# A change to a kernel

A Trainium2 kernel in raw Bass. Each change is traced through the code before it is run; then its result is given, and at the end why.

## The inputs

From the reference program:

~~~python
D_MODEL = 1024
BATCH = 1
SEQ = 512
DEPTH = 2
N_MIXERS = 3
D_FF = 2816
LN_EPS = 1e-5
ALPHA = (2 * DEPTH) ** 0.25
BETA = (8 * DEPTH) ** -0.25
GRID_W = 64
NA_HEADS = 16
NA_HEAD_DIM = D_MODEL // NA_HEADS
NA_ROWS = 8
NA_COLS = 16
NA_QB = 16
HGRN_HEAD_DIM = 128
HGRN_HEADS = D_MODEL // HGRN_HEAD_DIM
HGRN_CHUNK = 64
S5_GROUP_CH = 16
S5_STATE = 64
S5_GROUPS = D_MODEL // S5_GROUP_CH
S5_GROUP_BLOCK = 16
N_NA_LAYERS = (DEPTH + N_MIXERS - 1) // N_MIXERS
N_HGRN_LAYERS = (DEPTH + N_MIXERS - 2) // N_MIXERS
N_S5_LAYERS = (DEPTH + N_MIXERS - 3) // N_MIXERS
kernel_name = 'hybrid_na_hgrn2_s5_macaron_deepnorm_encoder'
_drawn_inputs = setup_inputs
def setup_inputs(seed: int = 0) -> dict:
    key = jax.random.key(seed)
    ks = jax.random.split(key, 24)
    d = D_MODEL
    def nrm(k, shape, s):
        return jax.random.normal(k, shape, jnp.float32) * s
    s5_shape = (N_S5_LAYERS, 2, S5_GROUPS, S5_STATE)
    n_idx = jnp.arange(S5_STATE, dtype=jnp.float32)
    return {
        'x': nrm(ks[0], (BATCH, SEQ, d), 1.0),
        'c': nrm(ks[1], (BATCH, d), 1.0),
        'ada_w': nrm(ks[2], (DEPTH, d, 9 * d), d ** -0.5),
        'ada_b': nrm(ks[3], (DEPTH, 9 * d), 0.01),
        'ln_g': 1.0 + nrm(ks[4], (DEPTH, 3, d), 0.01),
        'ln_b': nrm(ks[5], (DEPTH, 3, d), 0.01),
        'ffn_w_in': nrm(ks[6], (DEPTH, 2, d, 2 * D_FF), d ** -0.5),
        'ffn_w_out': nrm(ks[7], (DEPTH, 2, D_FF, d), BETA * D_FF ** -0.5),
        'na_w_qkv': nrm(ks[8], (N_NA_LAYERS, d, 3 * d), d ** -0.5),
        'na_rpb': nrm(ks[9], (N_NA_LAYERS, NA_HEADS, 2 * NA_ROWS - 1, 2 * NA_COLS - 1), 0.1),
        'na_w_out': nrm(ks[10], (N_NA_LAYERS, d, d), BETA * d ** -0.5),
        'hgrn_w_in': nrm(ks[11], (N_HGRN_LAYERS, d, 5 * d), d ** -0.5),
        'hgrn_lb_logits': nrm(ks[12], (2, DEPTH, d), 0.1),
        'hgrn_norm_g': 1.0 + nrm(ks[13], (N_HGRN_LAYERS, d), 0.01),
        'hgrn_w_out': nrm(ks[14], (N_HGRN_LAYERS, d, d), BETA * d ** -0.5),
        's5_a_re': -0.5 + nrm(ks[15], s5_shape, 0.01),
        's5_a_im': math.pi * n_idx + nrm(ks[16], s5_shape, 0.01),
        's5_log_dt': jax.random.uniform(ks[17], (N_S5_LAYERS, 2, S5_GROUPS), jnp.float32, math.log(1e-3), math.log(1e-1)),
        's5_b_re': nrm(ks[18], (N_S5_LAYERS, S5_GROUPS, S5_STATE, S5_GROUP_CH), (2 * S5_GROUP_CH) ** -0.5),
        's5_b_im': nrm(ks[19], (N_S5_LAYERS, S5_GROUPS, S5_STATE, S5_GROUP_CH), (2 * S5_GROUP_CH) ** -0.5),
        's5_c_re': nrm(ks[20], (N_S5_LAYERS, S5_GROUPS, S5_GROUP_CH, S5_STATE), S5_STATE ** -0.5),
        's5_c_im': nrm(ks[21], (N_S5_LAYERS, S5_GROUPS, S5_GROUP_CH, S5_STATE), S5_STATE ** -0.5),
        's5_d': nrm(ks[22], (N_S5_LAYERS, d), 1.0),
        's5_w_out': nrm(ks[23], (N_S5_LAYERS, d, 2 * d), BETA * d ** -0.5),
    }
def setup_inputs(seed=0):
    import zlib
    import numpy as np
    out = dict(_drawn_inputs(seed))
    spreads = {}
    factors = {'ada_b': 7.337, 'na_rpb': 8.0, 'hgrn_lb_logits': 8.0, 'hgrn_norm_g': 8.0}
    for name, (base, spread) in spreads.items():
        noise = np.random.default_rng([zlib.crc32(name.encode()), seed]).standard_normal(out[name].shape)
        drawn = base * np.exp(spread * noise) if base else spread * noise
        out[name] = jnp.asarray(drawn.astype(out[name].dtype))
    for name, factor in factors.items():
        out[name] = (out[name] * factor).astype(out[name].dtype)
    return out
~~~

## The kernel

This version passes the check below. Parts that the changes do not touch are left out, as marked.

~~~python
from contextlib import ExitStack
import concourse.bass as bass
from concourse import mybir
class Phase:
    def __init__(self, kind, iters, body, kt, ffn=None, layer=None, sub=None, half=None, tile0=0, mixer=None, last=False,
                 per_tile=1, ln=None):
        self.kind, self.iters, self.body, self.kt = kind, iters, body, kt
        self.ffn, self.layer, self.sub, self.half, self.tile0 = ffn, layer, sub, half, tile0
        self.mixer, self.last, self.per_tile, self.ln = mixer, last, per_tile, ln
        self.ada = None
class AdaRide:
    def __init__(self, n, ride0, layer, half0, start=0):
        self.n, self.ride0, self.layer, self.half0, self.start = n, ride0, layer, half0, start
P = 128
# ... lines 15 to 22 left out
D = 1024
# ... lines 24 to 26 left out
LAYERS = 2
MODS = 9
EPS = 1e-5
ALPHA = (2 * LAYERS) ** 0.25
# ... lines 31 to 59 left out
HM = D // 2
HT = HM // P
ROW_GROUP = P // HT
ROW_BANK = 6
MAX_RIDES = 6
# ... lines 65 to 70 left out
class Semaphores:
    def __init__(self, sem):
# ... lines 73 to 79 left out
        self.g_ready = sem("g_ready")
# ... lines 81 to 115 left out
        self.rows_copied = sem("rows_copied")
        self.rows_turned = sem("rows_turned")
        self.mods_taken = sem("mods_taken")
        self.fin_in = sem("fin_in")
# ... lines 120 to 177 left out
        self.hrstd_done = sem("hrstd_done")
        self.n1_done = sem("n1_done")
        self.n2_done = sem("n2_done")
        self.hhi_done = sem("hhi_done")
        self.ho_ready = sem("ho_ready")
        self.hconst = sem("hconst")
        self.am_zero = sem("am_zero")
        self.w_loaded = [sem(f"w_loaded{s}") for s in range(5)]
        self.boot_loaded = [sem(f"boot_loaded{s}") for s in range(8)]
        self.ada_loaded = [sem(f"ada_loaded{s}") for s in range(4)]
        self.tab_loaded = [sem(f"tab_loaded{s}") for s in range(2)]
def plan_phases():
    phases = []
    def add(**k):
        phases.append(Phase(**k))
    for ffn in range(4):
        layer, sub = ffn // 2, ffn % 2
        for half, pairs in enumerate(HALF_PAIRS):
            add(kind="in", ffn=ffn, layer=layer, sub=sub, half=half, iters=pairs // 2, body=4, kt=KT, tile0=half * HALF_PAIRS[0])
            add(kind="out", ffn=ffn, layer=layer, sub=sub, half=half, iters=KT // 2, body=4, kt=pairs // 2, tile0=half * HALF_PAIRS[0],
                last=half == 1, per_tile=2, ln=[0, 2, 3, 5][ffn])
        if ffn == 0:
            add(kind="na", iters=NA_HEADS // 2, body=3, kt=KT)
            add(kind="out", ffn=None, mixer="na", iters=KT // 4, body=4, kt=KT, last=True, per_tile=1, ln=1)
        if ffn == 2:
# ... lines 203 to 209 stand in the diff
    assert half == [2 * MODS, 2 * MODS]
    unit = pair = otile = stat = 0
    uses, last_user = [0] * 5, [None] * 5
    for n, ph in enumerate(phases):
        ph.n = n
        ph.u0, ph.p0, ph.y0, ph.t0 = unit, pair, otile, stat
        ph.uses, ph.last_user = list(uses), list(last_user)
        for s in range(ph.body):
            uses[s] += ph.iters
            last_user[s] = unit + (ph.iters - 1) * ph.body + s
        unit += ph.iters * ph.body
        if ph.kind == "in":
            pair += 2 * ph.iters
        if ph.kind == "out":
            otile += KT
            if ph.last:
                stat += KT - 1
    phases[-1].units = unit
    return phases
def build(nc, x_in, c_in, ada_w, ada_b, ln_g, ln_b, ffn_w_in, ffn_w_out, na_w_qkv, na_rpb, na_w_out,
          hgrn_w_in, hgrn_lb_logits, hgrn_norm_g, hgrn_w_out, out):
    phases = plan_phases()
    ctx = ExitStack()
    with ctx:
        def sb(name, shape, dt=F32, where=ctx):
            return where.enter_context(nc.sbuf_tensor(name, shape, dt))
# ... lines 236 to 257 left out
        mods = sb("mods", [P, LAYERS, MODS, KT])
# ... lines 259 to 273 left out
        with reg:
# ... lines 275 to 278 left out
            ada_raw = [sb(f"ada_raw{i}", [P, 2, HM], where=reg) for i in range(4)]
            acc = sb("acc", [P, D], where=reg)
            acc_out = sb("acc_out", [P, D], where=reg)
            mod_rows = sb("mod_rows", [P, MAX_RIDES * P], where=reg)
# ... lines 283 to 334 left out
        def last_gain(h):
            return s_tmp[h % 2][:]
        def last_shift(h):
            return g32[h % 2][:]
        def out_half(h):
            return x_tok[:, h // 2, (h % 2) * HM:(h % 2 + 1) * HM]
# ... lines 341 to 343 left out
        S = Semaphores(lambda name: ctx.enter_context(nc.semaphore(name)))
# ... lines 345 to 351 left out
        ada = ada_w.rearrange("l (k p) n -> l k p n", p=P)
        def unit_of(ph, i, s):
            return ph.u0 + ph.body * i + s
        def source(ph, i, s):
            if ph.kind == "in":
                col = (ph.tile0 + s // 2) * P + (F if s % 2 else 0)
                return win[ph.layer, ph.sub, :, :, bass.ds(i * (2 * P) + col, P)]
# ... lines 359 to 362 left out
            if ph.ffn is None:
# ... lines 364 to 366 left out
            return wout[ph.layer, ph.sub, :, k0:k0 + ph.kt, bass.ds(i * (2 * P) + (s // 2) * P, P)]
        def slot_free(eng, sem, ph, i, s):
            if isinstance(i, int) and i == 0:
                if ph.last_user[s] is not None:
# ... lines 371 to 375 left out
        def drive(eng, convert, finish, end, after, ride=None, tail=None, gather=None):
            for n, ph in enumerate(phases):
                def steps(i):
                    for s in range(ph.body):
                        convert(ph, i, s)
                        finish(ph, i - 1, s)
                        if ride is not None and ph.ada is not None:
# ... lines 383 to 391 left out
                if ph.ada is not None and ph.ada.start == 1:
                    steps(1)
                    first = 2
                if ph.mixer is not None:
# ... lines 396 to 399 left out
                nxt = phases[n + 1] if n + 1 < len(phases) else None
                if tail is not None and ph.mixer is not None:
                    tail(ph, nxt)
                for s in range(0 if tail is not None and ph.mixer is not None else max(ph.body, 4)):
                    if nxt is not None and s < min(nxt.body, 4) and not (ph.last and s == 3):
# ... lines 405 to 407 left out
                    if ride is not None and ph.ada is not None and s == 2:
                        gather(ph, ph.iters - 1)
                    if ride is not None and nxt is not None and nxt.ada is not None and nxt.ada.start == 0 and s < 4:
# ... lines 411 to 413 left out
                if nxt is not None and nxt.body == 5:
# ... lines 415 to 419 left out
        def g_base(ph):
            return phases[ph.n - 1].p0
        @block.sync
        def _(sp):
            def load(ph, i, s):
                slot_free(sp, S.w_lo_done, ph, i, s)
                if ph.kind == "hg" and s == 4 and isinstance(i, int):
                    sp.wait_ge(S.unit_done, ph.u0)
                sp.dma_start(raw[s][:, 0:ph.kt, :], source(ph, i, s)).then_inc(S.w_loaded[s], 16)
            def ada_loads(ph, i, s):
                ride = i + ph.ada.ride0
                if not (isinstance(ride, int) and ride == 0):
                    if s == 3:
                        sp.wait_ge(S.acc_out_ready, ride + BOOT_Q)
                    else:
                        sp.wait_ge(S.ada_step, (ride - 1) * (KT - 1) + (BOOT_STEPS + 2 * s + 2))
                sp.dma_start(ada_raw[s][:], ada[ph.ada.layer, 2 * s:2 * s + 2, :, bass.ds((i + ph.ada.half0) * HM, HM)].rearrange("k p n -> p k n")
                             ).then_inc(S.ada_loaded[s], 16)
            def tab_loads(i):
                for hp in range(2):
                    if not isinstance(i, int):
                        sp.wait_ge(S.bias_done, i * 2 + hp - 1)
                    sp.dma_start(tab[hp][:].rearrange("p a b -> p (a b)"),
                                 bass.AP(tensor=table, offset=i * (2 * (RPB_R + 1) * TAB_C) + hp * (RPB_R + 1) * TAB_C,
                                         ap=[[1, QB], [TAB_C, ROWS], [1, ROWS * TAB_C]])).then_inc(S.tab_loaded[hp], 16)
            def boot_load(q, row):
                k0, k1 = BOOT_K0[q], BOOT_K0[q + 1]
                src = ada[0, row, :, 0:2 * D].rearrange("p (m c) -> p m c", m=2)[:, :, k0 * P:k1 * P]
                if q == 0:
                    b, dst = row, boot[row][:]
                else:
                    b = (q - 1) * 4 + row // 2
                    dst = boot[b][:, (row % 2) * HM:(row % 2 + 1) * HM]
                    if row == 0 and q == 1:
                        sp.wait_ge(S.ada_step, 4)
                    elif row == 0:
                        sp.wait_ge(S.acc_out_ready, 1)
                sp.dma_start(dst.rearrange("p (m c) -> p m c", m=2), src).then_inc(S.boot_loaded[b], 16)
            def x_load(h):
                c = slice(h * HM, (h + 1) * HM)
                sp.dma_start(x_tok[:, :, c], x_in[0, :, c].rearrange("(t p) d -> p t d", p=P)).then_inc(S.x_loaded[h], 16)
            sp.dma_start(vrow[40:48, 2, :], c_in.rearrange("b (r p) -> (b r) p", p=P)).then_inc(S.c_in, 16)
            sp.dma_start(vrow[0:8, 2, :], hgrn_norm_g.rearrange("l (r p) -> (l r) p", p=P)).then_inc(S.c_in, 16)
            sp.dma_start(vrow[8:40, 2, :], hgrn_lb_logits.rearrange("a l (r p) -> (a l r) p", p=P)).then_inc(S.c_in, 16)
            for row in range(4):
                boot_load(0, row)
            x_load(0)
            sp.dma_start(vrow[0:72, 0, :], ada_b[0].rearrange("(r p) -> r p", p=P)).then_inc(S.small_in, 16)
            sp.dma_start(vrow[0:72, 1, :], ada_b[1].rearrange("(r p) -> r p", p=P)).then_inc(S.small_in, 16)
            sp.dma_start(vrow[72:120, 0, :], ln_g.rearrange("l s (r p) -> (l s r) p", p=P)).then_inc(S.small_in, 16)
            sp.dma_start(vrow[72:120, 1, :], ln_b.rearrange("l s (r p) -> (l s r) p", p=P)).then_inc(S.small_in, 16)
            for row in range(4, 8):
                boot_load(0, row)
            load(phases[0], 0, 0)
            load(phases[0], 0, 1)
            x_load(1)
            for row in range(8):
                boot_load(1, row)
            load(phases[0], 0, 2)
            load(phases[0], 0, 3)
            for row in range(8):
# ... lines 481 to 488 stand in the diff
                if ph.kind == "na":
# ... lines 490 to 495 stand in the diff
                        if ph.ada is not None:
                            ada_loads(ph, i, s)
                    if ph.kind == "na":
                        tab_loads(i)
                nxt = phases[n + 1] if n + 1 < len(phases) else None
                for s in range(4):
                    if nxt is not None and s < nxt.body:
                        load(nxt, 0, s)
                    if nxt is not None and nxt.ada is not None and nxt.ada.start == 0:
# ... lines 505 to 516 stand in the diff
            sp.wait_ge(S.out_done, 16 * 8)
        @block.scalar
        def _(act):
            def convert(ph, i, s):
                act.wait_ge(S.w_loaded[s], lot(ph, i, s))
                slot_free(act, S.unit_done, ph, i, s)
                nc.scalar.activation(w_hi[s][:, 0:ph.kt, :], raw[s][:, 0:ph.kt, :], ACT.Copy).then_inc(S.w_hi_done, 1)
            def finish(ph, i, s):
                if ph.kind == "in" and s % 2 == 1:
                    pair = ph.p0 + s // 2 + i * 2
                    act.wait_ge(S.unit_done, unit_of(ph, i, s) + 1)
                    act.wait_ge(S.pair_free, pair + 1)
                    nc.scalar.activation(s_tmp[s // 2][:], ps[:, s - 1, :], ACT.Silu).then_inc(S.silu_done, 1)
                if ph.kind == "out" and ph.last and s % ph.per_tile == ph.per_tile - 1:
                    j = s // ph.per_tile
                    tile = i * (ph.body // ph.per_tile) + j
                    act.wait_ge(S.y_read, tile + ph.y0 + 3)
                    act.wait_ge(S.qsum_done, tile + ph.t0 + 2)
                    nc.scalar.activation(sq[:], x[:, bass.ds(tile, 1)], ACT.Square).then_inc(S.sq_done, 1)
                if ph.kind == "out" and ph.last and s == 2 and isinstance(i, int) and i == ph.iters - 1:
                    nc.scalar.activation(warm[:], one[:], ACT.Sqrt)
                if ph.kind == "na":
                    if s == 0:
                        act.wait_ge(S.unit_done, unit_of(ph, i, s) + 1)
                        if not (isinstance(i, int) and i == 0):
                            act.wait_ge(S.s_mm, i * 2)
# ... lines 543 to 670 left out
            def after(ph, nxt):
# ... lines 672 to 674 left out
                if nxt is not None and nxt.body > 3:
# ... lines 676 to 710 left out
            convert(phases[0], 0, 0)
            convert(phases[0], 0, 1)
# ... lines 713 to 715 left out
            convert(phases[0], 0, 2)
            convert(phases[0], 0, 3)
# ... lines 718 to 721 left out
        def _(dve):
# ... lines 723 to 731 left out
            def finish(ph, i, s):
                if ph.kind == "in" and s % 2 == 1:
                    par = s // 2
                    pair = i * 2 + par + ph.p0
# ... lines 736 to 740 left out
                    nc.vector.tensor_tensor(g_lo[:, bass.ds(i * 2 + par, 1)], g32[par][:],
                                            g_hi[:, bass.ds(i * 2 + par, 1)].bitcast(F32), ALU.subtract).then_inc(S.g_ready, 1)
                if ph.kind == "out" and s % ph.per_tile == ph.per_tile - 1:
# ... lines 744 to 747 left out
                    bank = MIX_OUT_BANK[i][s] if ph.mixer is not None else 4 + j % 2
# ... lines 749 to 754 left out
                    else:
                        if ph.ffn is None:
# ... lines 757 to 761 left out
                        if ph.mixer is None:
# ... lines 763 to 766 left out
                if ph.kind == "na":
                    later = not (isinstance(i, int) and i == 0)
                    if s == 0 and later:
                        attend_0(i - 1)
                    if s == 1:
                        dve.wait_ge(S.unit_done, unit_of(ph, i, s) + 1)
                        if later:
                            dve.wait_ge(S.s_mm, i * 2)
                        nc.vector.tensor_copy(k_sb[:].rearrange("p a b -> p (a b)"), ps[:, 1, :]).then_inc(S.k_ready, 1)
                        if later:
                            attend_1(i - 1)
                    if s == 2:
                        add_bias(i, 0)
                        add_bias(i, 1)
                if ph.kind == "hg":
                    hgrn_step(i, s)
            def add_square(ph, tile):
                dve.wait_ge(S.zeroed, 2 * (ph.ln + 1))
                dve.wait_ge(S.qsum_done, tile + ph.t0 + 2)
                dve.wait_ge(S.sq_done, tile + ph.ln * KT + 1)
                nc.vector.tensor_tensor(qsum[:], qsum[:], sq[:], ALU.add).then_inc(S.qsum_done, 1)
            def mixer_tail(ph, nxt):
                last = ph.iters - 1
                finish(ph, last, 0)
                finish(ph, last, 1)
                convert(nxt, 0, 0)
# ... lines 793 to 805 stand in the diff
                dve.wait_ge(S.s_mm, head + 1)
                dve.wait_ge(S.bias_done, head + 1)
                if not (isinstance(j, int) and j == 0):
                    dve.wait_ge(S.pt_mm, head - 1)
                nc.vector.memset(gate[:, hp:hp + 1], 0.0)
                for cb in range(CB):
                    ins = nc.vector.tensor_tensor_reduce(
                        out=p_sb[hp][:, cb], in0=ps[:, SCORE_BANK[hp][cb // 2], (cb % 2) * KEYS:(cb % 2 + 1) * KEYS],
                        in1=bias[hp][:, VARIANT[cb]], scale=1.0, scalar=NEG, op0=ALU.add, op1=ALU.max,
                        accum_out=p_max[hp][:, cb:cb + 1])
                ins.then_inc(S.bias_add, 1)
                dve.wait_ge(S.bias_add, head + 1)
                nc.vector.tensor_scalar(p_neg[hp][:], p_max[hp][:], -1.0, None, ALU.mult).then_inc(S.neg_done, 1)
            def probabilities(j, hp):
                head = j * 2 + hp
                dve.wait_ge(S.exp_done, head + 1)
                nc.vector.reciprocal(p_inv[hp][:], p_sum[hp][:]).then_inc(S.inv_done, 1)
                dve.wait_ge(S.inv_done, head + 1)
                for cb in range(CB):
                    ins = nc.vector.tensor_scalar(p_sb[hp][:, cb], p_sb[hp][:, cb], p_inv[hp][:, cb:cb + 1], None, ALU.mult)
                ins.then_inc(S.p_ready, 1)
            def attended(j):
                dve.wait_ge(S.pv_mm, j * 2 + 2)
                nc.vector.tensor_copy(zt[0][:].rearrange("p (r c) -> p c r", r=ROWS),
                                      ps[:, 7, ::-1].rearrange("p (c r) -> p c r", r=ROWS)).then_inc(S.o_copied, 1)
                dve.wait_ge(S.o_copied, j + 1)
# ... lines 832 to 894 left out
            def decay(i, d):
# ... lines 896 to 905 left out
                nc.vector.tensor_tensor(lg[d][:].rearrange("p (c t) -> p c t", t=CH), b,
                                        b[:, :, ref:ref + 1].to_broadcast([P, NCH, CH]), ALU.subtract).then_inc(S.dd_done, 1)
# ... lines 908 to 918 left out
            def masked(j, d):
# ... lines 920 to 925 left out
                nc.vector.copy_predicated(am[d][:].rearrange("p (a b) -> p a b", b=P),
                                          tri[d][:].rearrange("p (a b) -> p a b", a=1).to_broadcast([P, T // P, P]),
                                          ps[:, product_bank(j, d), :].rearrange("p (a b) -> p a b", b=P)).then_inc(S.am_ready, 1)
            def states(j, d):
# ... lines 930 to 933 left out
                for m, ch in enumerate(order[:-1]):
# ... lines 935 to 953 left out
            def ada_steps(slot, steps, k, w, row, last, arrived, width=HM):
                dve.wait_ge(*arrived)
                if k == 0:
                    if not (isinstance(slot, int) and slot == 0):
                        dve.wait_ge(S.acc_out_ready, slot)
                    nc.vector.tensor_scalar(acc[:, 0:width], w, c_silu[:, row:row + 1], None, ALU.mult).then_inc(S.ada_step, 1)
                    return
                dve.wait_ge(S.ada_step, steps + k)
                if k < last:
                    nc.vector.scalar_tensor_tensor(out=acc[:, 0:width], in0=w, scalar=c_silu[:, row:row + 1], in1=acc[:, 0:width],
# ... lines 964 to 967 left out
                nc.vector.scalar_tensor_tensor(out=acc_out[:, 0:width], in0=w, scalar=c_silu[:, row:row + 1], in1=acc[:, 0:width],
                                               op0=ALU.mult, op1=ALU.add).then_inc(S.acc_out_ready, 1)
            def ride_ada(ph, i, s):
                ride = i + ph.ada.ride0
                for k in (2 * s, 2 * s + 1):
                    ada_steps(ride + BOOT_Q, ride * (KT - 1) + BOOT_STEPS, k, ada_raw[s][:, k % 2, :], k, KT - 1,
                              (S.ada_loaded[s], ride * 16 + 16))
            def boot_steps(q, rows):
                for k in rows:
                    if q == 0:
                        w, width, arrived = boot[k][:], D, (S.boot_loaded[k], 16)
                    else:
                        b = (q - 1) * 4 + k // 2
                        w, width, arrived = boot[b][:, (k % 2) * HM:(k % 2 + 1) * HM], HM, (S.boot_loaded[b], 48)
                    ada_steps(q, BOOT_BASE[q], k, w, k, BOOT_DVE[q] - 1, arrived, width)
            def copy_rows(ph, i):
                if isinstance(i, int) and i < ph.ada.start:
                    return
                dve.wait_ge(S.ada_reduced, i + ph.ada.ride0 + BOOT_Q + 1)
                nc.vector.tensor_copy(mod_rows[:, bass.ds(i * P, P)], ps[:, ROW_BANK, 0:P]).then_inc(S.rows_copied, 1)
            def take_mods(ph):
                n = ph.iters - ph.ada.start
                layer, h0 = ph.ada.layer, ph.ada.half0 + ph.ada.start
                c0, c1 = h0 * HT, (h0 + n) * HT
                at = ROW_BANK * 512
                dve.wait_ge(S.rows_turned, ph.ada.n + 1)
                nc.vector.tensor_tensor(mods[:, layer].rearrange("p a b -> p (a b)")[:, c0:c1].rearrange("p (i c) -> p i c", c=HT),
                                        flat[:, at:at + n * P].rearrange("p (i c r) -> p i c r", c=HT, r=ROW_GROUP)[:, :, :, 0],
                                        vec[:, layer, c0:c1].rearrange("p (i c) -> p i c", c=HT), ALU.add).then_inc(S.mods_taken, 1)
                dve.wait_ge(S.mods_taken, ph.ada.n + 1)
# ... lines 998 to 1000 left out
                col(nc.vector.tensor_tensor(mods[:, 0, 0:2, c], ps[:, 7, 0:2 * KT].rearrange("p (m k) -> p m k", k=KT)[:, :, c],
                                            vec[:, 0, 0:2 * KT].rearrange("p (m k) -> p m k", k=KT)[:, :, c], ALU.add))
                col(nc.vector.tensor_scalar(A[:, 0, c], mods[:, 0, 1, c], 1.0, 1.0 / ALPHA, ALU.add, ALU.mult))
                nc.vector.tensor_copy(B[:, 0, c], mods[:, 0, 0, c]).then_inc(S.norm_done, BOOT_K0[q + 1] - BOOT_K0[q])
            def columns(n, layer, sub):
                g = vec[:, 0, 72 + (n - 1) * KT:72 + n * KT]
                b = vec[:, 1, 72 + (n - 1) * KT:72 + n * KT]
                sc = mods[:, layer, 3 * sub + 1]
                sh = mods[:, layer, 3 * sub]
                t = small[:, 2, 0:KT]
                col(nc.vector.tensor_scalar(t, sc, 1.0, None, ALU.add))
                col(nc.vector.tensor_tensor(A[:, n], g, t, ALU.mult))
                col(nc.vector.tensor_tensor(t, b, t, ALU.mult))
                col(nc.vector.tensor_tensor(B[:, n], t, sh, ALU.add))
            def scale(n, layer, sub):
                col(nc.vector.tensor_scalar(M[:, n], mods[:, layer, 3 * sub + 2], 1.0 if sub == 1 else 0.5, None, ALU.mult))
            def low_parts(n, k):
                dve.wait_ge(S.h32_done, n * KT + k + 1)
                nc.vector.tensor_tensor(h_lo[:, k, :], h32[k % 2][:], h_hi[:, k, :].bitcast(F32), ALU.subtract).then_inc(S.h_ready, 1)
            def after(ph, nxt):
                if ph.ada is not None:
                    take_mods(ph)
                    if ph.n == 0:
                        scale(0, 0, 0)
                    if ph.n == 2:
                        columns(1, 0, 1)
# ... lines 1027 to 1033 stand in the diff
                        columns(4, 1, 1)
                        scale(4, 1, 1)
                    if ph.n == 11:
                        columns(5, 1, 2)
                        scale(5, 1, 2)
                if ph.kind != "out" or not ph.last:
                    return
                n = ph.ln
                def centre(k):
                    nc.vector.tensor_tensor(x[:, k, :], x[:, k, :], ps[:, 6, :], ALU.subtract).then_inc(S.cent_done, 1)
                def normalise(k):
                    if k < DVE_CENTRED:
                        dve.wait_ge(S.cent_done, DVE_CENTRED * n + k + 1)
                    else:
                        dve.wait_ge(S.pool_cent_done, (KT - DVE_CENTRED) * n + k - DVE_CENTRED + 1)
                    nc.vector.tensor_tensor(x[:, k, :], x[:, k, :], ps[:, 7, :], ALU.mult).then_inc(S.norm_done, 1)
                blocks = T // P
                dve.wait_ge(S.stat_done, 2 * n + 1)
                nc.vector.tensor_copy(tok[:, 0], ps[:, 6, 0:blocks]).then_inc(S.mean_taken, 1)
                dve.wait_ge(S.mean_taken, n + 1)
                nc.vector.tensor_tensor(tok[:, 1], tok[:, 0], tok[:, 0], ALU.mult).then_inc(S.tok_done, 1)
                dve.wait_ge(S.tok_done, 2 * n + 1)
                dve.wait_ge(S.stat_done, 2 * n + 2)
                nc.vector.scalar_tensor_tensor(out=tok[:, 2], in0=ps[:, 7, 0:blocks], scalar=EPS, in1=tok[:, 1],
                                               op0=ALU.add, op1=ALU.subtract).then_inc(S.tok_done, 1)
                dve.wait_ge(S.tok_done, 2 * n + 2)
# ... lines 1060 to 1070 left out
                for k in range(1, DVE_CENTRED):
                    centre(k)
                    normalise(k)
                if nxt is not None and nxt.body > 3:
                    convert(nxt, 0, 3)
                for k in range(DVE_CENTRED, KT):
                    normalise(k)
                    low_parts(n + 1, k - DVE_CENTRED)
                for k in range(KT - DVE_CENTRED, KT - 2):
                    low_parts(n + 1, k)
                low_parts(n + 1, KT - 2)
                low_parts(n + 1, KT - 1)
            def finished():
                dve.wait_ge(S.rstd_done, NLN)
                nc.vector.scalar_tensor_tensor(out=tok[:, 1], in0=tok[:, 0], scalar=-1.0, in1=tok[:, 3],
                                               op0=ALU.mult, op1=ALU.mult).then_inc(S.shift_done, 1)
                dve.wait_ge(S.fin_in, 16 * 4)
                for m, h in enumerate(FIN_DVE):
                    dve.wait_ge(S.fin_mm, FIN_TURNED[h])
                    nc.vector.scalar_tensor_tensor(out=out_half(h), in0=ps[:, FIN_BANK[h], :], scalar=tok[:, 0, h // 2:h // 2 + 1],
                                                   in1=last_gain(h), op0=ALU.subtract, op1=ALU.mult).then_inc(S.fin_centred, 1)
                    dve.wait_ge(S.fin_centred, m + 1)
                    nc.vector.scalar_tensor_tensor(out=out_half(h), in0=out_half(h), scalar=tok[:, 3, h // 2:h // 2 + 1],
                                                   in1=last_shift(h), op0=ALU.mult, op1=ALU.add).then_inc(S.fin_ready[h], 1)
                h = FIN_LAST
                dve.wait_ge(S.fin_ready[h], 1)
# ... lines 1097 to 1102 stand in the diff
            nc.vector.tensor_copy(vec[:, 2, 0:48], ps[:, 6, 2 * P:2 * P + 48]).then_inc(S.vec_done, 1)
            dve.wait_ge(S.vec_done, 1)
            for dr in range(2):
                l0 = vec[:, 2, 8 + dr * 16:16 + dr * 16]
                l1 = vec[:, 2, 16 + dr * 16:24 + dr * 16]
                mx = small[:, 2, 0:KT]
                col(nc.vector.tensor_tensor(mx, l0, l1, ALU.max))
                col(nc.vector.tensor_tensor(small[:, 0, dr * KT:(dr + 1) * KT], l0, mx, ALU.subtract))
                lb_in = nc.vector.tensor_tensor(small[:, 1, dr * KT:(dr + 1) * KT], l1, mx, ALU.subtract)
                if dr == 0:
                    col(lb_in)
            lb_in.then_inc(S.lb_act, 1)
            dve.wait_ge(S.silu_c, 1)
            boot_steps(0, range(8))
            dve.wait_ge(S.vec_mm, 2)
            for t in range(2):
                ins = nc.vector.tensor_copy(vec[:, t, 0:120], ps[:, 6, t * P:t * P + 120])
            ins.then_inc(S.vec_done, 1)
            dve.wait_ge(S.vec_done, 2)
            dve.wait_ge(S.lb_act, 2)
            col(nc.vector.tensor_tensor(small[:, 2], small[:, 0], small[:, 1], ALU.add))
            col(nc.vector.reciprocal(small[:, 3], small[:, 2]))
            col(nc.vector.tensor_tensor(lb[:].rearrange("p a b -> p (a b)"), small[:, 1], small[:, 3], ALU.mult))
            col(nc.vector.tensor_scalar(lb1[:], lb[:], -1.0, 1.0, ALU.mult, ALU.add))
            convert(phases[0], 0, 0)
            boot_columns(0)
            convert(phases[0], 0, 1)
            low_parts(0, 0)
            low_parts(0, 1)
            boot_steps(1, range(0, 4))
            low_parts(0, 2)
            low_parts(0, 3)
            boot_steps(1, range(4, 7))
            convert(phases[0], 0, 2)
            boot_columns(1)
            convert(phases[0], 0, 3)
            boot_steps(2, range(0, 4))
            low_parts(0, 4)
            low_parts(0, 5)
            boot_steps(2, range(4, 7))
            col(nc.vector.tensor_scalar(AG[:], vec[:, 0, 72:120].rearrange("p (a b) -> p a b", b=KT), ALPHA, None, ALU.mult))
            col(nc.vector.tensor_scalar(AB[:], vec[:, 1, 72:120].rearrange("p (a b) -> p a b", b=KT), ALPHA, None, ALU.mult))
            col(nc.vector.tensor_copy(AG[:, NLN - 1], vec[:, 0, 112:120]))
            col(nc.vector.tensor_copy(AB[:, NLN - 1], vec[:, 1, 112:120]))
# ... lines 1147 to 1154 stand in the diff
            nc.gpsimd.memset(ident[:], 0.0).then_inc(S.hconst, 1)
            pool.wait_ge(S.hconst, 1)
            nc.gpsimd.affine_select(out=ident[:], in_=ident[:], compare_op=ALU.not_equal, fill=1.0, base=0,
                                    pattern=[[-1, P]], channel_multiplier=1).then_inc(S.const_done, 1)
            nc.gpsimd.memset(zsum[:], 0.0).then_inc(S.tab_zero, 1)
            def restart_sums(n):
                if n > 0:
                    pool.wait_ge(S.stat_done, 2 * n)
                    if n == 4:
                        pool.wait_ge(S.inter_mm, 2 * HEADS)
                else:
                    pool.wait_ge(S.tab_init, 16)
                nc.gpsimd.memset(zsum[:], 0.0).then_inc(S.zeroed, 1)
                nc.gpsimd.memset(qsum[:], 0.0).then_inc(S.zeroed, 1)
                pool.wait_ge(S.zeroed, 2 * (n + 1))
            def next_residual(n):
                for k in range(KT):
                    pool.wait_ge(S.h32_done, (n + 1) * KT + k + 1)
                    nc.gpsimd.tensor_scalar(x[:, k, :], x[:, k, :], AG[:, n, k:k + 1], AB[:, n, k:k + 1],
                                            ALU.mult, ALU.add).then_inc(S.x_ready, 1)
            def centre(ph):
                n = ph.ln
                pool.wait_ge(S.y_read, ph.y0 + KT + 2)
                pool.wait_ge(S.mean_copied, n + 1)
                for k in range(DVE_CENTRED, KT):
                    nc.gpsimd.tensor_tensor(x[:, k, :], x[:, k, :], mean[:], ALU.subtract).then_inc(S.pool_cent_done, 1)
# ... lines 1181 to 1185 left out
            def last_gains():
                pool.wait_ge(S.fin_in, 16 * 4)
                for m, h in enumerate(FIN_ACT):
                    pool.wait_ge(S.fin_scaled, m + 1)
                    nc.gpsimd.tensor_tensor(out_half(h), out_half(h), last_gain(h), ALU.mult).then_inc(S.fin_ready[h] if h == FIN_LAST else S.pool_cent_done, 1)
                    if h != FIN_LAST:
                        pool.wait_ge(S.pool_cent_done, (KT - DVE_CENTRED) * (NLN - 1) + m + 1)
                        nc.gpsimd.tensor_tensor(out_half(h), out_half(h), last_shift(h), ALU.add).then_inc(S.fin_ready[h], 1)
# ... lines 1194 to 1203 left out
            def make_mask():
# ... lines 1205 to 1208 left out
                for n, (v, j0, j1, step, chan, base) in enumerate(tests):
# ... lines 1210 to 1243 left out
            def gates(i):
# ... lines 1245 to 1251 left out
                for d in range(2):
# ... lines 1253 to 1259 left out
                    nc.gpsimd.tensor_tensor(part(qg[d][:]), part(e1[d][:]),
                                            gam[d][:, lo:lo + NCH - 1].rearrange("p (a b) -> p a b", b=1).to_broadcast([P, NCH - 1, CH]),
                                            ALU.mult).then_inc(S.qg_done, 1)
            first = True
            for ph in phases:
# ... lines 1265 to 1297 left out
        def _(pe):
            def unit(ph, i, s, bank, hi, lo, first, start, stop, ready=None, at0=0, between=None):
                pe.wait_ge(S.w_lo_done, unit_of(ph, i, s) + 1)
                for k in range(ph.kt):
                    if ready is not None:
                        pe.wait_ge(ready[0], ready[1] + k + 1)
                    if between is not None and k == ph.kt - 2:
# ... lines 1305 to 1310 left out
            def first_units(ph, banks, n, free=None):
                for k in range(KT):
                    pe.wait_ge(S.h_hi_done, n * KT + k + 1)
                    for s, bank in enumerate(banks):
                        joins = 3 if s == 3 else 0
                        if k == joins:
                            pe.wait_ge(S.w_lo_done, ph.u0 + s + 1)
                            if free is not None and s % 2 == 0:
# ... lines 1319 to 1322 left out
                for s, bank in enumerate(banks):
# ... lines 1324 to 1341 left out
            def token_sums(bank, src, first):
                for b in range(T // P):
                    ins = nc.tensor.matmul(ps[:, bank, b:b + 1], src[:, b * P:(b + 1) * P], mean_w[:, 0:1], start=first and b == 0,
                                           stop=not first and b == T // P - 1, skip_group_check=True)
                return ins
            def spread(bank, row):
                for b in range(T // P):
                    ins = nc.tensor.matmul(ps[:, bank, b * P:(b + 1) * P], tok[:, row, b:b + 1].to_broadcast([P, P]), ident[:],
# ... lines 1350 to 1396 left out
            def reduce_boot(q):
                k0, n = BOOT_K0[q], BOOT_K0[q + 1] - BOOT_K0[q]
                column = lambda k: (k // n) * KT + k0 + k % n
                if q > 0:
# ... lines 1401 to 1403 left out
                    for k in range(2 * n):
                        nc.tensor.matmul(ps[:, 7, column(k):column(k) + 1], boot[b][:, HM + k * P:HM + (k + 1) * P], c_silu[:, KT - 1:KT],
# ... lines 1406 to 1411 left out
            def x_turned(h):
                pe.wait_ge(S.x_loaded[h], 16)
                for k in range(h * HT, (h + 1) * HT):
                    if k >= 3:
                        pe.wait_ge(S.xt_done, k - 2)
                    for t in range(T // P):
                        ins = nc.tensor.transpose(ps[:, X_BANK[k % 3], t * P:(t + 1) * P], x_tok[:, t, k * P:(k + 1) * P], ident[:])
                    ins.then_inc(S.xt_mm, 1)
            def boot_high(s, ks):
                pe.wait_ge(S.w_lo_done, s + 1)
                for k in ks:
                    pe.wait_ge(S.h_hi_done, k + 1)
                    nc.tensor.matmul(ps[:, s, :], w_hi[s][:, k, :], h_hi[:, k, :], start=k == 0, stop=False)
                    nc.tensor.matmul(ps[:, s, :], w_lo[s][:, k, :], h_hi[:, k, :], start=False, stop=False)
            def boot_low(s, ks):
                for k in ks:
                    pe.wait_ge(S.h_ready, k + 1)
                    ins = nc.tensor.matmul(ps[:, s, :], w_hi[s][:, k, :], h_lo[:, k, :], start=False, stop=k == KT - 1)
                if ks[-1] == KT - 1:
                    ins.then_inc(S.unit_done, 1)
            def boot_idle(times):
                for _ in range(times):
                    nc.tensor.matmul(ps[:, 2, 0:P], ident[:], ident[:], start=True, stop=True)
            def boot_busy(times):
                for _ in range(times):
# ... lines 1437 to 1444 stand in the diff
                    ins = nc.tensor.matmul(ps[c * ROW_GROUP:(c + 1) * ROW_GROUP, ROW_BANK, 0:P], one[:].to_broadcast([P, ROW_GROUP]),
# ... lines 1446 to 1452 stand in the diff
                ins.then_inc(S.rows_turned, 1)
            def keys(j):
                pe.wait_ge(S.v_ready, j + 1)
                if not (isinstance(j, int) and j == 0):
                    pe.wait_ge(S.pt_ready1, j)
                for w in range(CB * 2):
                    src = v_win[:, w // 2].rearrange("p a b -> p (a b)")[:, (w % 2) * P:(w % 2 + 1) * P]
                    ins = nc.tensor.transpose(ps[:, 5 + w // 4, (w % 4) * P:(w % 4 + 1) * P], src, ident[:])
                ins.then_inc(S.vkey_mm, 1)
            def attend(j, part):
                if part == 0:
                    if not (isinstance(j, int) and j == 0):
                        values(j - 1)
                    keys(j)
                if part == 1:
                    turn(j, 0)
                if part == 2:
                    turn(j, 1)
            def scores(i):
                pe.wait_ge(S.q_ready, i + 1)
                pe.wait_ge(S.k_ready, i + 1)
                if isinstance(i, int) and i == 0:
                    pe.wait_ge(S.v_ready, 1)
                else:
                    pe.wait_ge(S.bias_add, i * 2)
# ... lines 1478 to 1518 left out
            def hgrn(j, part):
# ... lines 1520 to 1562 left out
                if part == 3:
# ... lines 1564 to 1572 left out
                    for d in range(2):
# ... lines 1574 to 1576 left out
                        for m, ch in enumerate(order[1:]):
# ... lines 1578 to 1619 left out
            for ph in phases:
                def ride_in(i):
                    if ph.ada is not None and not (isinstance(i, int) and i < ph.ada.start):
                        reduce_ada(ph, i)
                if ph.kind == "in":
                    def units(i):
                        if ph.half == 0 and isinstance(i, int) and ph.n == 0:
                            pe.wait_ge(S.pair_free, 2)
                        elif ph.half == 0 and isinstance(i, int):
                            first_units(ph, range(4), ph_h(ph), ph.p0)
                        else:
                            for s in range(4):
                                if s % 2 == 0:
                                    pe.wait_ge(S.pair_free, i * 2 + (ph.p0 + s // 2 + 1))
# ... lines 1634 to 1638 left out
                if ph.kind == "out":
                    hi, lo = (ona_hi, ona_lo) if ph.mixer == "na" else (ohg_hi, ohg_lo) if ph.mixer == "hg" else (g_hi, g_lo)
                    def units(i, between=None):
                        for s in range(4):
                            j = s // ph.per_tile
                            mid = between if s == 3 else None
                            if ph.mixer is not None:
# ... lines 1646 to 1648 left out
                            else:
# ... lines 1650 to 1652 left out
                                unit(ph, i, s, 4 + j % 2, hi, lo, None, s % 2 == 0, s % 2 == 1,
                                     (S.g_ready, a + g_base(ph)) if s < 2 else None, a, mid)
                            if s == 1:
                                ride_in(i)
                if ph.kind in ("in", "out"):
                    peeled = ph.kind == "in" and ph.half == 0 or ph.ada is not None and ph.ada.start == 1
# ... lines 1659 to 1661 left out
                    if ph.mixer is None:
                        with pe.Fori(1 if peeled else 0, ph.iters - 1 if closing else ph.iters) as i:
                            units(i)
                    if ph.ada is not None:
# ... lines 1666 to 1669 left out
                if ph.kind == "na":
# ... lines 1671 to 1689 left out
                    last, nxt = ph.iters - 1, phases[ph.n + 1]
# ... lines 1691 to 1702 left out
                if ph.kind == "hg":
# ... lines 1704 to 1727 left out
                    last, nxt = ph.iters - 1, phases[ph.n + 1]
# ... lines 1729 to 1741 left out
_INS = ['x', 'c', 'ada_w', 'ada_b', 'ln_g', 'ln_b', 'ffn_w_in', 'ffn_w_out', 'na_w_qkv', 'na_rpb', 'na_w_out',
        'hgrn_w_in', 'hgrn_lb_logits', 'hgrn_norm_g', 'hgrn_w_out']
_OUTS = [((1, 512, 1024), 'float32')]
def kernel(**inputs):
# ... lines 1746 to 1755 left out
    for i, (shape, dtype) in enumerate(_OUTS):
# ... lines 1757 to 1762 left out
~~~

## The check

Each version is built for the chip and then run in the instruction-level simulator with its race detector on. The run must end, and the outputs must be finite and agree with the reference within bounds. A version can fail by a data race, a semaphore race, a deadlock, NaN or inf, wrong values, a read of memory that it has not written, or a refusal by the build. The simulator fills memory that was never written with NaN and refuses most reads of bytes that still belong to an earlier tile. The race detector takes semaphore waits and drains, with what follows from them, as order. Queue order serves between TensorE's matmuls and transposes, except in the row-tile case below; on another engine it does not order a compute instruction's write after an earlier compute instruction's read, whatever the distance. It also counts as data races, when nothing orders them, two engines on one PSUM bank and 32-partition quadrant, reads included; two matmuls from different row tiles of one tiling mode into one bank and quadrant; and two Pool instructions in which different Q7 cores both read or both write the same 16 partitions, the cores being counted from each operand's start partition. A wait on an engine's compute instruction covers its earlier compute instructions. Most reads of SBUF or PSUM bytes last written under another tensor's name are refused, padding included.

## Change 1, to the kernel above

~~~diff
--- before.py
+++ after.py
@@ -203,7 +203,7 @@
             add(kind="hg", iters=HEADS, body=5, kt=KT)
             add(kind="out", ffn=None, mixer="hg", iters=KT // 4, body=4, kt=KT, last=True, per_tile=1, ln=4)
     half, ride = [4, 0], 0
-    for m, (n, layer, start) in enumerate(((0, 0, 0), (1, 0, 0), (2, 0, 1), (6, 1, 0), (7, 1, 0), (8, 1, 0), (11, 1, 1))):
+    for m, (n, layer, start) in enumerate(((0, 0, 1), (1, 0, 0), (2, 0, 0), (6, 1, 1), (7, 1, 0), (8, 1, 0), (11, 1, 0))):
         phases[n].ada = AdaRide(m, ride - start, layer, half[layer] - start, start)
         half[layer] += phases[n].iters - start
         ride += phases[n].iters - start
@@ -481,8 +481,6 @@
                 boot_load(2, row)
             sp.wait_ge(S.tab_zero, 1)
             sp.dma_start(table[:].rearrange("h r c -> (h r) c").rearrange("(a b) c -> a (b c)", b=2), zsum[:, 0:2 * TAB_C]).then_inc(S.tab_init, 16)
-            for s in range(4):
-                ada_loads(phases[0], 0, s)
             sp.wait_ge(S.tab_init, 16)
             sp.dma_start(table[:, 0:RPB_R, 16:16 + RPB_C], na_rpb[0]).then_inc(S.tab_in, 16)
             for n, ph in enumerate(phases):
@@ -490,6 +488,8 @@
                     sp.wait_ge(S.tab_in, 16)
                     sp.wait_ge(S.unit_done, ph.u0)
                     tab_loads(0)
+                if ph is phases[-1]:
+                    sp.wait_ge(S.g_ready, phases[n - 1].p0 + 2 * phases[n - 1].iters)
                 with sp.Fori(1, ph.iters) as i:
                     for s in range(ph.body):
                         load(ph, i, s)
@@ -505,12 +505,10 @@
                         ada_loads(nxt, 0, s)
                 if nxt is not None and nxt.body == 5:
                     load(nxt, 0, 4)
-                if nxt is phases[-1]:
-                    sp.wait_ge(S.g_ready, ph.p0 + 2 * ph.iters)
-                    for h in range(2):
-                        for dst, src in ((last_gain(h), ln_g), (last_shift(h), ln_b)):
-                            row = src[LAYERS - 1, 2:3, h * HM:(h + 1) * HM]
-                            sp.dma_start(dst, row.to_broadcast([P, HM])).then_inc(S.fin_in, 16)
+            for h in range(2):
+                for dst, src in ((last_gain(h), ln_g), (last_shift(h), ln_b)):
+                    row = src[LAYERS - 1, 2:3, h * HM:(h + 1) * HM]
+                    sp.dma_start(dst, row.to_broadcast([P, HM])).then_inc(S.fin_in, 16)
             for h in (0, 2, 1, 3, 4, 5, 6, 7):
                 sp.wait_ge(S.fin_ready[h], 2 if h == FIN_LAST else 1)
                 sp.dma_start(out[0, (h // 2) * P:(h // 2 + 1) * P, (h % 2) * HM:(h % 2 + 1) * HM], out_half(h)).then_inc(S.out_done, 16)
@@ -793,13 +791,7 @@
                 finish(ph, last, 2)
                 add_square(ph, KT - 2)
                 convert(nxt, 0, 1)
-                if nxt.ada is not None:
-                    ride_ada(nxt, 0, 0)
-                    ride_ada(nxt, 0, 1)
                 convert(nxt, 0, 2)
-                if nxt.ada is not None:
-                    ride_ada(nxt, 0, 2)
-                    ride_ada(nxt, 0, 3)
                 finish(ph, last, 3)
             def add_bias(j, hp):
                 head = j * 2 + hp
@@ -1027,7 +1019,7 @@
                         scale(1, 0, 1)
                         columns(2, 0, 2)
                         scale(2, 0, 2)
-                    if ph.n == 6:
+                    if ph.n == 7:
                         columns(3, 1, 0)
                         scale(3, 1, 0)
                     if ph.n == 8:
@@ -1097,6 +1089,7 @@
                 nc.vector.tensor_tensor(out_half(h), out_half(h), last_shift(h), ALU.add).then_inc(S.fin_ready[h], 1)
             nc.vector.memset(one[:], 1.0).then_inc(S.const_done, 1)
             nc.vector.memset(eps_col[:], EPS).then_inc(S.const_done, 1)
+            nc.vector.memset(mod_rows[:], 0.0).then_inc(S.rows_copied, 1)
             nc.vector.memset(mean_w[:], 1.0 / D).then_inc(S.pair_free, 2)
             nc.vector.memset(head_w[:], 1.0 / P).then_inc(S.y_read, 2)
             dve.wait_ge(S.vec_mm, 1)
@@ -1147,8 +1140,6 @@
             boot_columns(2)
             low_parts(0, 6)
             low_parts(0, 7)
-            for s in range(4):
-                ride_ada(phases[0], 0, s)
             drive(dve, convert, finish, end, after, ride_ada, mixer_tail, copy_rows)
         @block.gpsimd
         def _(pool):
@@ -1437,8 +1428,7 @@
                     nc.tensor.matmul(ps[:, 6, :], w_hi[0][:, 0, :], w_hi[0][:, 0:4, :], start=True, stop=True)
             def reduce_ada(ph, i):
                 pe.wait_ge(S.acc_out_ready, i + ph.ada.ride0 + BOOT_Q + 1)
-                if not (ph.ada.n == 0 and isinstance(i, int) and i == 0):
-                    pe.wait_ge(S.rows_copied, i + ph.ada.ride0)
+                pe.wait_ge(S.rows_copied, i + ph.ada.ride0 + 1)
                 if ph.ada.n > 0:
                     pe.wait_ge(S.mods_taken, ph.ada.n)
                 for c in range(HT):
@@ -1446,7 +1436,7 @@
                                            acc_out[:, c * P:(c + 1) * P], start=True, stop=True)
                 ins.then_inc(S.ada_reduced, 1)
             def turn_rows(ph):
-                pe.wait_ge(S.rows_copied, ph.ada.ride0 + ph.iters)
+                pe.wait_ge(S.rows_copied, ph.ada.ride0 + ph.iters + 1)
                 for m, i in enumerate(range(ph.ada.start, ph.iters)):
                     at = ROW_BANK * 512 + m * P
                     ins = nc.tensor.transpose(flat[:, at:at + P], mod_rows[:, i * P:(i + 1) * P], ident[:])
~~~

### Trace

1. The diff in order.
 - `plan_phases`: `start` moves from phases 2 and 11 to phases 0 and 6, changing `ride0`, `half0` and the slots of `mod_rows`.
 - SP prologue: the ride 0 loads into `ada_raw` are removed.
 - SP loop: a `g_ready` wait is added before the last phase's Fori.
 - SP tail: the four `fin_in` DMAs into `s_tmp` and `g32` move behind the loop.
 - `mixer_tail`: the rides for `nxt` are removed.
 - `after`: `columns(3)` and `scale(3)` move from phase 6 to phase 7.
 - DVE prologue: a memset of `mod_rows` with `rows_copied` +1 is added.
 - DVE boot: the four `ride_ada(phases[0], 0, s)` are removed.
 - PE: the `rows_copied` targets in `reduce_ada` and `turn_rows` rise by 1.

2. Plan totals. Phases 0 to 3 are ffn 0, 4 is na, 5 its out, 6 to 9 ffn 1, 10 to 13 ffn 2. `HALF_PAIRS` is left out; 22 pairs give 11 "in" trips per FFN, and `MAX_RIDES = 6` fits 6 and 5. Layer 0: 5 + 4 + 5 = 14 rides on top of 4 boot halves, so 18. Layer 1: 5 + 4 + 5 + 4 = 18. The assertion `[18, 18]` holds.

3. Are the modulations ready when used? Layer 0: phase 0 covers halves 4–8, and `scale(0,0,0)` needs mod 2, halves 4 and 5. Phase 2 ends at half 17, before `columns(1)` and `columns(2)`. Layer 1: phase 6 covers 0–4, phase 7 covers 5–8, phase 8 covers 9–13, phase 11 covers 14–17. `scale(3,1,0)` needs half 5, which phase 6 no longer supplies, but the call now follows phase 7. `columns(4)` and `scale(4)` together need up to half 11, after phase 8; `columns(5)` and `scale(5)` need up to 17, after phase 11. Normalisation 3 begins after phase 9 through `low_parts(n + 1, ...)`, so two phases of slack remain. The order of the `col` calls does not change.

4. SP ride 0. `ride0 = 0 - 1 = -1`. The first load is in `sp.Fori(1, ph.iters)`, where i is a register, so the exemption for ride 0 does not apply. Could the waits hang? At i = 1, s = 3 waits `acc_out_ready >= 0 + BOOT_Q`; the three boot reductions give 3. Slots 0–2 wait `ada_step >= BOOT_STEPS - 5 + 2s`, at most `BOOT_STEPS - 1`. Boot does 7 + 6 + 6 such steps on DVE without any ride load, so the waits are met. `ada_loaded[s]` reaches 16 for ride 0, and DVE asks `(i - 1) * 16 + 16 = 16`. A middle trip, i = 3, asks 48 after three loads; the last, i = 5, asks 80.

5. DVE, phase 0. `start == 1` runs `steps(1)` and then a loop from 2. `copy_rows(ph, 0)` returns on `i < ph.ada.start`; its callers in `steps` are partly left out. PE's `ride_in(0)` is skipped with an int 0 because half 0 is peeled. Both sides skip exactly trip 0. Phase 6 is likewise half 0 and peeled; its ride 14 asks `acc_out_ready >= 17`, which is 3 + 14 completed.

6. `rows_copied`. The memset gives 1. PE at ride 0 waits `1 - 1 + 1 = 1`; at i = 3 it waits 3, the memset plus two copies; `turn_rows` of phase 0 waits `-1 + 6 + 1 = 6`, the memset plus five copies. Phase 1 has `ride0 = 5`, so i = 0 waits 6 and its turn waits 10. Phase 2: `ride0 = 9`, i = 0 waits 10. The counts agree, and all increments are DVE's.

7. Is the memset a second unordered write of `mod_rows`? The first `copy_rows` waits `ada_reduced >= 4`, whose fourth increment PE raises only after waiting `rows_copied >= 1`, so memset, PE and copy form a chain. Could another tensor share these bytes at the start? `mod_rows` is allocated in the same `reg` block after `acc`, which boot uses. Placements outside the printed lines, such as `x_tok` and `boot`, cannot be read off, so no conflict is shown. The float memset into SBUF is legal for DVE.

8. Phase 2 with `start` 0. SP loads its trip 0 at the tail of phase 1, and DVE's tail rides under `nxt.ada.start == 0`, the branch phase 1 also takes. On PE, `peeled` becomes false, and Fori begins at 0 with `ride_in(i)` on a register, so trip 0 is reduced. `take_mods` now takes n = 5: columns 0–639 from bank 6, so the fifth transpose is in bank 7. Does bank 7 clash? Boot's DVE reads of it precede on DVE the copies PE waits for, and phase 3's statistics are later TensorE writes. The later matmuls there must follow DVE's `take_mods` read: phase 3's statistics depend on DVE's y results, produced after `after(phase 2)`. That orders it.

9. Phase 11 with `start` 0. Trip 0 is loaded and ridden at the tail of phase 10, with acc slot 28 + 3 and all earlier rides finished. `reduce_ada` uses bank 6; statistics 3 used it after phase 9. PE waits `acc_out_ready`, raised by DVE after its own reads, and DVE's `low_parts` waited for `h32_done`, which descends from the centring with the copied mean. n = 4 fills bank 6 exactly. No stale reader remains.

10. Removed mixer ride: with phase 6 starting at 1, SP also issues no trip 0 load, since the tail asks `start == 0`. No wait is left without its increment.

11. Final gains. SP waits `g_ready >= p0 + 2 * iters` of the preceding "in" phase before the last Fori; that phase's trip 0 weights are already queued, so DVE and PE can reach the count. The four DMAs still follow that wait, so the last reads of `s_tmp` and `g32` are ordered before them. Consumers wait `fin_in >= 64`; SP's last loop needs nothing from them, so no cycle forms. `fin_in` is waited only at its full total; the Trainium skill's DMA page says only the full count proves arrival.

12. Forecast: the counts, slots and bank uses close. The riskiest new access is the early memset of `mod_rows`, ordered before the copies by `pe.wait_ge(S.rows_copied, i + ph.ada.ride0 + 1)`; the unseen placement is the residual risk. The version is expected to pass.

Verdict before the run: it passes the check (chance of passing: 82 in 100).

### Result

The version passed the check. It also gave the right result on a Trainium2 chip.

## Why change 1 passed

A near version read memory that it had not written, or went out of bounds:

~~~text
RuntimeError: Attempt to read data for sbuf tensor mods (id: 39) accessed memory that's partially uninitialized
~~~

From that version to this one:

~~~diff
--- before.py
+++ after.py
@@ -1020,5 +1020,5 @@
                         columns(2, 0, 2)
                         scale(2, 0, 2)
-                    if ph.n == 6:
+                    if ph.n == 7:
                         columns(3, 1, 0)
                         scale(3, 1, 0)
~~~

The place most easily broken is layer 1's first modulation set. With phase 6 at `start` 1 and (taking 6 trips: `[2 * MODS, 2 * MODS]` fixes only the sum of an FFN's two "in" phases at 11, but the kernel before the change passed with these calls after phase 6, so it needed halves 0 to 5 there, and `MAX_RIDES` allows no more than 6) 5 rides, `take_mods` after phase 6 writes halves 0 to 4, columns 0 to 19 of `mods[:, 1]`. `scale(3, 1, 0)` reads `mods[:, 1, 2]`, columns 16 to 23, so it needs halves 4 and 5. Half 5, columns 20 to 23, comes only with phase 7, whose four rides cover halves 5 to 8.

The line that keeps this right is `if ph.n == 7:`. In `after`, `take_mods(ph)` runs first, so by then all eight columns are written. Normalisation 3, whose index `columns(3, 1, 0)` carries, comes after phase 9; the readers of `M[:, 3]`, which `scale(3, 1, 0)` writes, are not printed.

The near version differs only by `if ph.n == 6:`. Its message, a read of `mods` that is "partially uninitialized", fits: half of that operand had no writer yet. The message names no instruction, but of the two calls that the differing line moves, only `scale(3, 1, 0)` reads unwritten columns; `columns(3, 1, 0)` needs only halves 0 to 3. The kernel before the change was protected by phase 6's `start` 0: six rides covered halves 0 to 5.

The deciding rule is the check's own: a version can fail by a read of memory that it has not written. The coverage count comes from the code.

The trace in hindsight. Step 3 decided it: phase 6 "no longer supplies" half 5, and the call now follows phase 7, which does. That is exactly the fault of the near version. One false detail: step 9 says "statistics 3 used it after phase 9", but phase 9 belongs to ffn 1, whose `ln` is 2; the ordering argument is not changed by it. Steps 2 and 3 rested on trip counts from the left-out `HALF_PAIRS`, step 5 on left-out callers in `steps`, and step 7 on unseen placement of `mod_rows`. The pass shows no conflict from these under the check; the correct chip run agrees.

To carry over. When a change shifts how many slices each phase produces, recount which phase writes the last slice that each consumer reads, and check that the consumer's phase condition moved with it.
